# A change to a kernel

A Trainium2 kernel in raw Bass. Each change is traced through the code before it is run; then its result is given, and at the end why.

## The inputs

From the reference program:

~~~python
D_MODEL = 1024
BATCH = 1
SEQ = 128
DEPTH = 2
DEC_BATCH = 1
DEC_SEQ = 512
PAST_LEN = 128
GRID_W = 64
HEAD_DIM = 64
BLOCK = 128
ROPE_THETA = 10000.0
RET_HEADS = 4
RET_WIDTH = RET_HEADS * HEAD_DIM
GQA_HEADS = 4
GQA_KV_HEADS = 2
GQA_WIDTH = GQA_HEADS * HEAD_DIM
SSD_HEADS = 4
SSD_HEAD_DIM = 64
SSD_INNER = SSD_HEADS * SSD_HEAD_DIM
SSD_GROUPS = 2
SSD_STATE = 128
SSD_CONV = 3
SSD_CONV_DIM = SSD_INNER + 2 * SSD_GROUPS * SSD_STATE
SWA_HEADS = 4
SWA_KV_HEADS = 2
SWA_WIDTH = SWA_HEADS * HEAD_DIM
WINDOW = 128
MIX_WIDTH = RET_WIDTH + GQA_WIDTH + SSD_INNER + SWA_WIDTH
D_FF = -(-(8 * D_MODEL) // (3 * 256)) * 256
IN_SPLITS = (RET_WIDTH, RET_WIDTH, RET_WIDTH, RET_WIDTH,
             GQA_WIDTH, GQA_KV_HEADS * HEAD_DIM, GQA_KV_HEADS * HEAD_DIM,
             SSD_INNER, SSD_CONV_DIM, 2 * SSD_HEADS,
             SWA_WIDTH, SWA_KV_HEADS * HEAD_DIM, SWA_KV_HEADS * HEAD_DIM)
IN_WIDTH = sum(IN_SPLITS)
ALPHA = (2.0 * DEPTH) ** 0.25
~~~

The reference program's inputs, by name, type and shape:

~~~text
x_prompt: float32 [1, 128, 1024]
x_sample: float32 [1, 512, 1024]
cache_gqa_k: float32 [1, 2, 128, 2, 64]
cache_gqa_v: float32 [1, 2, 128, 2, 64]
cache_swa_k: float32 [1, 2, 128, 2, 64]
cache_swa_v: float32 [1, 2, 128, 2, 64]
state_ret: float32 [1, 2, 2, 4, 64, 64]
state_ssd: float32 [1, 2, 2, 4, 64, 128]
c: float32 [1, 1024]
c_ctx: float32 [1024]
ada_w: float32 [2, 1024, 6144]
ada_b: float32 [2, 6144]
w_in: float32 [2, 1024, 3080]
ret_decay: float32 [2, 2, 4]
ret_gn_g: float32 [2, 256]
gqa_q_norm: float32 [2, 64]
gqa_k_norm: float32 [2, 64]
ssd_conv_w: float32 [2, 3, 768]
ssd_conv_b: float32 [2, 768]
ssd_dt_bias: float32 [2, 2, 4]
ssd_a_log: float32 [2, 2, 4]
ssd_d: float32 [2, 4]
ssd_norm_g: float32 [2, 256]
swa_sink: float32 [2, 4]
w_out: float32 [2, 1024, 1024]
ln1_g: float32 [2, 1024]
ln1_b: float32 [2, 1024]
w_ffn_in: float32 [2, 1024, 5632]
w_ffn_out: float32 [2, 2816, 1024]
ln2_g: float32 [2, 1024]
ln2_b: float32 [2, 1024]
~~~

## The kernel

This version passes the check below. Parts that the changes do not touch are left out, as marked.

~~~python
from contextlib import ExitStack
import numpy as np
import concourse.bass as bass
from concourse import mybir
F32 = mybir.dt.float32
F32R = mybir.dt.float32r
ACT = mybir.ActivationFunctionType
ALU = mybir.AluOpType
AX = mybir.AxisListType.X
DM, DEPTH, HD, P = 1024, 2, 64, 128
CTX, LAT = 128, 512
TOK = CTX + LAT
NT = TOK // P
LT = LAT // P
CT = LT
KD = DM // P
# ... lines 17 to 22 stand in the diff
NMOD = 6 * DM // P
ALPHA = (2.0 * DEPTH) ** 0.25
SCALE = HD ** -0.5
NEG = -1.0e30
GRID = LAT + 3 * P
IN_SLABS = [("x", [(1792, 2048)], False), ("b", [(2048, 2304)], False), ("c", [(2304, 2560)], False),
            ("z", [(1536, 1792), (2560, 2568)], True), ("wq", [(2568, 2824)], True), ("wkv", [(2824, 3080)], True),
# ... lines 30 to 35 stand in the diff
ADA_GATE = KD // 2
RAW_COLS = KD * 264
GROUPS_BEFORE = [0]
for _, _, _tok in IN_SLABS:
    GROUPS_BEFORE.append(GROUPS_BEFORE[-1] + (NT if _tok else 4))
K_OUT = NIN
# ... lines 42 to 82 left out
def build(nc, x_prompt, x_sample, cache_gqa_k, cache_gqa_v, cache_swa_k, cache_swa_v, state_ret, state_ssd,
# ... lines 84 to 101 left out
    h_hi = fixed("h_hi", KD * TOK, F32R)[:].rearrange("p (k t) -> p k t", k=KD)
    h_lo = fixed("h_lo", KD * TOK, F32R)[:].rearrange("p (k t) -> p k t", k=KD)
# ... lines 104 to 111 left out
    mod = fixed("mod", NMOD * 2)[:].rearrange("p (m c) -> p m c", c=2)
    qk_gain = fixed("qk_gain", 384)
# ... lines 114 to 118 left out
    dec = fixed("dec", 5 * 12)[:].rearrange("p (i n) -> p i n", i=5)
# ... lines 120 to 137 left out
    g_qk = r0("g_qk", NT * 384).rearrange("p (t c) -> p t c", t=NT)
    g_v = r0("g_v", 6 * P).rearrange("p (t c) -> p t c", t=6)
    mix_s = r0("mix_s", NT * 256).rearrange("p (t c) -> p t c", t=NT)
# ... lines 141 to 168 left out
    mix_w = r3("mix_w", NT * 256).rearrange("p (t c) -> p t c", t=NT)
    mix_g = r3("mix_g", NT * 256).rearrange("p (t c) -> p t c", t=NT)
    mix_r = r3("mix_r", NT * 256).rearrange("p (t c) -> p t c", t=NT)
    rqT = r3("rqT", 2 * TOK).rearrange("p (j t) -> p j t", j=2)
    rkT = r3("rkT", 2 * TOK).rearrange("p (j t) -> p j t", j=2)
# ... lines 174 to 177 left out
    qkT = r3("qkT", 3 * 768).rearrange("p (j t) -> p j t", j=3)
    probs = r3("probs", 2 * TOK).rearrange("p (b c) -> p b c", b=2)
    pT = r3("pT", 2 * TOK).rearrange("p (b k q) -> p b k q", b=2, q=P)
# ... lines 181 to 187 stand in the diff
    r4b, _ = region(0)
    rsq = r4b("rsq", NT * 256).rearrange("p (t c) -> p t c", t=NT)
    rstat = r4b("rstat", 4 * 20).rearrange("p (i c) -> p i c", i=4)
    r4c, _ = region(0)
    toep_b = r4c("toep_b", GRID)
# ... lines 193 to 199 left out
    g_st = r7("g_st", 3 * 30).rearrange("p (i c) -> p i c", i=3)
# ... lines 201 to 219 left out
    hmid = r6("hmid", 2 * TOK).rearrange("p (b t) -> p b t", b=2)
# ... lines 221 to 224 left out
    def k_(name):
        lo, hi = CONST_AT[name]
        return cst[:, lo:hi]
    ident, ones, upper, lower = k_("ident"), k_("ones"), k_("upper"), k_("lower")
    ps = ctx.enter_context(nc.psum_tensor("ps", [P, 8 * 512], F32))[:]
    bank = [ps[:, 512 * b:512 * (b + 1)] for b in range(8)]
# ... lines 231 to 250 left out
    fm_turned = sem("fm_turned")
    fm_mid = sem("fm_mid")
    h_ready = sem("h_ready")
    in_done = sem("in_done")
    in_out = sem("in_out")
# ... lines 256 to 280 left out
    skip_ready = sem("skip_ready")
    ssd_gated = sem("ssd_gated")
    rms_act = sem("rms_act")
    mix_ready = sem("mix_ready")
    roped = sem("roped")
    g_normed = sem("g_normed")
    g_rms = sem("g_rms")
# ... lines 288 to 299 left out
    ret_d = sem("ret_dve")
    ret_a = sem("ret_act")
# ... lines 302 to 333 left out
    with nc.Block() as block:
# ... lines 335 to 347 left out
        def _(pe):
            pe.wait_ge(prow_in, 48)
            pe.transpose(bank[5][:, 0:16], crow, ident[0:16, 0:16]).then_inc(params_turned, 1)
# ... lines 351 to 382 left out
    with nc.Block() as block:
        @block.sync
        def _(sp):
# ... lines 386 to 440 left out
            for k in range(NIN):
                if k >= 2:
                    load_in(k)
                if k == 1:
                    sp.wait_ge(x_spilled, 16)
                    sp.wait_ge(h_ready, KD)
                if k == 2:
# ... lines 448 to 455 stand in the diff
            for m in range(KD):
                k = K_OUT + m
                load(k, slab(raw[k % 2], KD, P), out_v[:, bass.ds(l * KD, KD), m * P:(m + 1) * P])
                if m == 1:
                    sp.wait_ge(h_ready, 2 * KD)
                    sp.dma_start(x.rearrange("p t d -> p (t d)"), x_hold).then_inc(x_back, 16)
                    sp.dma_start(ln_gb[:, 0, :], lrow(ln1_g).to_broadcast([P, DM])).then_inc(ln_in[0], 16)
                    sp.dma_start(ln_gb[:, 1, :], lrow(ln1_b).to_broadcast([P, DM])).then_inc(ln_in[0], 16)
# ... lines 464 to 466 left out
            for part, nf in enumerate(FF_PARTS):
# ... lines 468 to 482 left out
                if part == 0:
                    sp.wait_ge(ln_out, NT)
                    sp.dma_start(ln_gb[:, 0, :], lrow(ln2_g).to_broadcast([P, DM])).then_inc(ln_in[1], 16)
                    sp.dma_start(ln_gb[:, 1, :], lrow(ln2_b).to_broadcast([P, DM])).then_inc(ln_in[1], 16)
# ... lines 487 to 517 left out
        def slab_read(eng, k):
            if k < NIN:
                return eng.wait_ge(in_done, GROUPS_BEFORE[k + 1])
# ... lines 521 to 529 left out
        def split_hi(eng, k, i=None, read=None, before=0):
            n, b = slab_size(k), k % 2
            if i is None:
                eng.wait_ge(raw_in[b], raw_count(k))
                if k >= 2:
                    slab_read(eng, k - 2)
            else:
                per_slab = raw_count(k + 2) - raw_count(k)
                eng.wait_ge(raw_in[b], i * (per_slab // 2) + raw_count(k))
                eng.wait_ge(read, i * 2 + before)
            eng.activation(w_hi[b][:, 0:n], raw[b][:, 0:n], ACT.Copy).then_inc(hi_ready, 1)
        def split_lo(eng, k, i=None):
            n, b = slab_size(k), k % 2
            eng.wait_ge(hi_ready, k + 1 if i is None else i + (k + 1))
            eng.tensor_tensor(w_lo[b][:, 0:n], raw[b][:, 0:n], w_hi[b][:, 0:n].bitcast(F32),
                              ALU.subtract).then_inc(lo_ready, 1)
# ... lines 546 to 559 left out
        def _(pe):
            freed = {}
            def take(b, by, value):
                if b in freed:
                    pe.wait_ge(*freed[b])
                freed[b] = (by, value)
# ... lines 566 to 569 left out
            pe.transpose(bank[3][:, 0:72], prow[:], ident[0:72, 0:72]).then_inc(params_turned, 1)
            def modulate(a, quarter, pair=None):
# ... lines 572 to 574 left out
                if quarter == 0:
                    landed = 16 * (a - ADA_IN + 1) if in_ff else 16 * (a // 2 + 1)
                    pe.wait_ge(ada_in[2 if in_ff else a % 2], landed if pair is None else pair * 16 + landed)
# ... lines 578 to 580 left out
                    pe.wait_ge(mod_ready, read if pair is None else pair + read)
# ... lines 582 to 588 left out
            def to_features(n, source):
                for k in range(KD):
                    i = n * KD + k
                    take(4 + k % 2, fm_mid, i + 1)
                    take(6 + k % 2, fm_mid, i + 1)
                    for t in range(LT):
                        pe.transpose(bank[4 + k % 2][:, t * P:(t + 1) * P], source(t, k), ident)
                    pe.transpose(bank[6 + k % 2][:, 0:P], source(CT, k), ident).then_inc(fm_turned, 1)
# ... lines 597 to 599 left out
            pe.wait_ge(h_ready, KD)
# ... lines 601 to 604 left out
            def project(k):
# ... lines 606 to 620 left out
                else:
                    for m in range(2):
                        for n in range(2):
                            take(g % 4, in_out, g + 1)
                            for q in range(KD):
                                cols, mc = slice(n * HALF, (n + 1) * HALF), slice(m * P, (m + 1) * P)
                                last = three(bank[g % 4][:, 0:HALF], wh[:, q, mc], wl[:, q, mc],
                                             h_hi[:, q, cols], h_lo[:, q, cols], q == 0, q == KD - 1)
                            last.then_inc(in_done, 1)
                            g += 1
                            modulate(k, 2 * m + n)
# ... lines 632 to 638 stand in the diff
                take(4 + m, st_ready, m + 1)
                for t in range(LT):
                    last = pe.transpose(bank[4 + m][:, t * P:(t + 1) * P], xbc[:, m, t * P:(t + 1) * P], ident)
                last.then_inc(ssd_turned, 1)
            take(4, st_ready, 5)
            for m in range(4):
                last = pe.transpose(bank[4][:, m * P:(m + 1) * P], xbc[:, m, CON:CON + P], ident)
            last.then_inc(ssd_turned, 1)
            take(5, st_ready, 6)
# ... lines 648 to 675 left out
            for t in range(NT):
# ... lines 677 to 692 left out
                if t < CT:
                    if t == 0:
                        pe.wait_ge(st_ready, 6 + 8)
                    take(3, y_out, t + 1)
# ... lines 697 to 700 left out
                take(4 + t % 2, y_out, t + 1)
                pe.wait_ge(pr_ready, 2 * (t + 1))
                for h in range(4):
                    for r in range(2):
# ... lines 705 to 711 stand in the diff
                for j in range(3):
                    take(4 + j, qk_ready, 4 * kind + j + 1)
                    for t in range(LT):
                        last = pe.transpose(bank[4 + j][:, t * P:(t + 1) * P], qkr[:, t, j * P:(j + 1) * P], ident)
                    last.then_inc(qk_turned, 1)
                take(7, qk_ready, 4 * kind + 4)
                for j in range(3):
                    pe.transpose(bank[7][:, j * P:(j + 1) * P], qkr[:, CT, j * P:(j + 1) * P], ident)
                pe.transpose(bank[7][:, 3 * P:4 * P], ck[kind][:], ident).then_inc(qk_turned, 1)
                pe.wait_ge(qk_ready, 4 * kind + 4)
                def scores(i):
# ... lines 723 to 729 left out
                    wide = key_count(name, t) > 4
# ... lines 731 to 734 left out
                    masked = [(tiles.index(o), m) for o, m in ((t - 1, "before"), (t + 1, "after"))
                              if name == "w" and t != CT and o in tiles]
# ... lines 737 to 771 left out
                for i in range(NI + 1):
                    if i < NI:
                        turn(i)
                    if i + 2 < NI:
# ... lines 776 to 781 stand in the diff
            last.then_inc(ret_k, 1)
            n_rs = 0
            pe.wait_ge(ret_qd, 4)
            for h in range(4):
                j, rows = h // 2, slice((h % 2) * HD, (h % 2 + 1) * HD)
                for kt in range(NT):
                    n_rs += 1
                    b = 5 + n_rs % 2
                    take(b, ret_p, n_rs)
# ... lines 791 to 797 left out
                    if kt == LT - 1:
                        for t in range(LT):
                            if h == 0 and t % 2 == 0:
                                take(t // 2, ret_norm, 1)
# ... lines 802 to 804 left out
                                          start=r == 0, stop=False)
                            for q in range(LT):
                                pe.wait_ge(ret_p, h * NT + q + 1)
# ... lines 808 to 813 stand in the diff
                pe.matmul(bank[2][:, h * HD:(h + 1) * HD], rctx[:, h, :],
                          r_v[:, CT, h * HD:(h + 1) * HD], start=True, stop=True).then_inc(ret_o, 1)
            pe.wait_ge(ret_kd, 2)
            take(7, ret_sto, 1)
            for r in range(2):
                for h in range(4):
                    last = pe.matmul(bank[7][0:HD, (4 * r + h) * HD:(4 * r + h + 1) * HD],
# ... lines 821 to 829 stand in the diff
                    b = j % 2
                    wh, wl = slab(w_hi[b], nk, P), slab(w_lo[b], nk, P)
                    if half == 0:
                        pe.wait_ge(lo_ready, k0 + j + 1 if i is None else i + (k0 + j + 1))
                    cols = slice(half * HALF, (half + 1) * HALF)
                    for q in range(nk):
                        if last_operand and i is None and j == half == 0 and q == nk - 1:
# ... lines 837 to 840 left out
                def turn_back(i, j):
                    ready, free = 2 * (n * KD + j + 1), n * KD + j + START
                    pe.wait_ge(back_ready, ready if i is None else i * 2 + ready)
                    pe.wait_ge(res_added, free if i is None else i + free)
                    for t in range(LT):
                        pe.transpose(bank[4][:, t * P:(t + 1) * P], back[:, j % 2, t * P:(t + 1) * P], ident)
                    pe.transpose(bank[5][:, 0:P], back[:, j % 2, LAT:TOK], ident).then_inc(back_turned, 1)
# ... lines 848 to 868 left out
            pe.wait_ge(h_ready, 3 * KD)
# ... lines 870 to 894 left out
        def _(ac):
            def act(out, in_, func=ACT.Copy, **kw):
                return ac.activation(out, in_, func, **kw)
# ... lines 898 to 918 stand in the diff
                ac.wait_ge(ret_d, 1)
                act(dec[:, 2, :], dec[:, 1, :], ACT.Ln).then_inc(ret_a, 1)
            ac.wait_ge(mod_ready, 1)
            middle(0, 0, KD)
            ac.wait_ge(x_spilled, 16)
            tok_out = {"z": None, "wq": w_qk[:, :, 0:256], "gq": g_qk[:, :, 0:256], "rv": r_v, "rg": r_g}
            def leave(k):
                name, _, tok = IN_SLABS[k]
                g = GROUPS_BEFORE[k]
                if tok:
                    for t in range(NT):
                        b = bank[g % 4]
                        ac.wait_ge(in_done, g + 1)
                        if name == "z":
                            act(z_act[:, t, :], b[:, 0:256], ACT.Silu)
                            last = act(dt_in[:, t * 8:(t + 1) * 8], b[:, 256:264])
                        elif name == "rg":
                            last = act(r_g[:, t, :], b[:, 0:256], ACT.Silu)
                        elif name in ("wkv", "gkv"):
                            qk, v = (w_qk, w_v) if name == "wkv" else (g_qk, g_v)
                            act(qk[:, t, 256:384], b[:, 0:P])
                            last = act(v[:, t, :], b[:, P:256])
                        else:
                            last = act(tok_out[name][:, t, :], b[:, 0:256])
                        last.then_inc(in_out, 1)
                        g += 1
                    return
                for m in range(2):
                    for half in range(2):
                        b = bank[g % 4]
                        ac.wait_ge(in_done, g + 1)
                        if name in ("rq", "rk"):
                            dst = (rqT if name == "rq" else rkT)[:, m, half * HALF:(half + 1) * HALF]
                            last = act(dst, b[:, 0:HALF])
                        else:
                            row = xbc_in[:, 2 * "xbc".index(name) + m, :]
                            if half == 0:
                                last = act(row[:, 1:1 + HALF], b[:, 0:HALF])
                            else:
                                act(row[:, 1 + HALF:1 + LAT], b[:, 0:LAT - HALF])
# ... lines 959 to 965 stand in the diff
                    log_gamma()
                if k == 2:
                    ac.wait_ge(pool_pads, 1)
                    ac.wait_ge(in_out, GROUPS_BEFORE[3])
                    for m in range(6):
                        act(xbc[:, m, 0:CON + P], xbc_in[:, m, 1:CON + P + 1], ACT.Identity,
                            scale=pcol[:, 48 + 6 + m:48 + 7 + m], bias=pcol[:, 66 + m:67 + m]).then_inc(conv_mid, 1)
                if k == 3:
# ... lines 974 to 978 left out
                    act(small[:, 3, :], small[:, 2, :], ACT.Exp, scale=-1.0).then_inc(sp_a, 1)
                if k == 4:
                    ac.wait_ge(sp_d, 2)
                    act(small[:, 5, :], small[:, 4, :], ACT.Ln).then_inc(sp_a, 1)
            ac.wait_ge(decays_dve, 1)
            for n, i in enumerate((10, 11, 12)):
                act(small[:, 13 + n, :], small[:, i, :], ACT.Exp).then_inc(decays_act, 1)
            for n in range(2 * NT):
# ... lines 987 to 989 left out
                act(seg, bank[1 + n % 2], ACT.Exp).then_inc(seg_exp, 1)
                if n == 0:
# ... lines 992 to 1009 stand in the diff
                    n, w = kind * NI + i, key_count("wg"[kind], t) * P
                    ac.wait_ge(nmax_ready, n + 1)
# ... lines 1012 to 1014 left out
                    ac.activation(probs[:, i % 2, 0:w], ps[:, b0:b0 + w], ACT.Exp, scale=SCALE,
                                  bias=rowsum[:, 0, t, h:h + 1],
                                  accum_out=rowsum[:, 1, t, h:h + 1]).then_inc(probs_ready, 1)
                    if kind == 0 and h == 3:
                        ac.wait_ge(sink_sum, t + 1)
                        act(rowsum[:, 3, t, :], rowsum[:, 2, t, :], ACT.Exp).then_inc(sink_exp, 1)
# ... lines 1021 to 1034 left out
            for r in range(2):
                for j in range(2):
                    lg = 8 + 2 * r + j
                    if r == 0:
                        act(rqd[:, r, j, :], k_("row"), ACT.Exp, scale=dec[:, 3, lg:lg + 1]).then_inc(ret_a, 1)
                    else:
                        act(rqd[:, r, j, :], k_("row"), ACT.Exp, scale=dec[:, 4, lg:lg + 1],
                            bias=dec513[:, j:j + 1]).then_inc(ret_a, 1)
            ac.wait_ge(ret_d, 3)
# ... lines 1044 to 1050 stand in the diff
            send(new_ret[0, bass.ds(l, 1)].rearrange("l r h d e -> d (l r h) e"),
                 rst_out[0:HD].rearrange("p (n e) -> p n e", n=8))
            ac.wait_ge(ret_d, 8)
# ... lines 1054 to 1061 stand in the diff
                        if k + 1 < K_ALL:
                            split_hi(ac, k + 1)
                    else:
                        split_hi(ac, k + 1, i, back_done, 2 * (n * KD + j) + START)
                    b = j % 2
                    tile = mod[:, gate + j, :] if i is None else mod[:, bass.ds(i + (gate + j), 1), :]
                    act(gates[:, b:b + 1, :] if i is not None else gates[:, b, :], tile).then_inc(gates_ready, 1)
                    ready = n * KD + j + 1
                    ac.wait_ge(gates_ready, ready if i is None else i + ready)
                    for half in range(2):
                        need = 2 * (n * KD + j) + half + 1
                        ac.wait_ge(back_done, need + START if i is None else i * 2 + (need + START))
                        src = bank[2 * b + half]
# ... lines 1075 to 1088 left out
            def layer_norm(n):
                ac.wait_ge(ln_d, 2 * n + 1)
                act(ln_r[:, 1, :], ln_r[:, 0, :], ACT.Ln).then_inc(ln_a, 1)
                ac.wait_ge(ln_a, 3 * n + 1)
                act(ln_r[:, 1, :], ln_r[:, 1, :], ACT.Exp, scale=-0.5).then_inc(ln_a, 1)
                ac.wait_ge(ln_d, 2 * n + 2)
                for t in range(NT):
                    last = act(x[:, t, :], x[:, t, :], ACT.Identity, scale=ln_r[:, 1, t:t + 1],
                               bias=ln_r[:, 2, t:t + 1])
# ... lines 1098 to 1103 left out
            for part, nf in enumerate(FF_PARTS):
                def one(i, j, k):
# ... lines 1106 to 1110 left out
                    def at_(v):
                        return v if i is None else i * 2 + v
                    for half in range(2):
                        cols = slice(half * HALF, (half + 1) * HALF)
                        ac.wait_ge(gate_done, at_(2 * f + half + 1))
# ... lines 1116 to 1129 left out
        def _(ve):
            steps = [0]
            def step(ins):
                steps[0] += 1
                ins.then_inc(dve_step, 1)
                ve.wait_ge(dve_step, steps[0])
            def tt(out, a, b, op=ALU.mult):
                return ve.tensor_tensor(out, a, b, op)
            def ts(out, a, s1, s2, op0, op1=ALU.bypass):
                return ve.tensor_scalar(out, a, s1, s2, op0, op1)
            def wide(ap, n):
                return ap.unsqueeze(len(ap.shape)).to_broadcast(list(ap.shape) + [n])
            ve.sem_inc(res_added, START)
            ve.sem_inc(act_ready, 2)
            ve.wait_ge(params_turned, 1)
            ve.tensor_copy(pcol[:], bank[3][:, 0:72]).then_inc(params_ready, 1)
            ve.wait_ge(params_ready, 1)
# ... lines 1147 to 1159 stand in the diff
                ve.wait_ge(ret_a, 1)
                ts(dec[:, 1, :], dec[:, 0, :], -1.0, 1.0, ALU.mult, ALU.add).then_inc(ret_d, 1)
                ve.wait_ge(ret_d, 1)
                step(ts(dec[:, 3, :], dec[:, 1, :], -1.0, None, ALU.add))
                step(tt(dec[:, 3, :], dec[:, 3, :], dec[:, 0, :], ALU.add))
                step(ve.reciprocal(dec[:, 4, :], dec[:, 1, :]))
                step(tt(dec[:, 3, :], dec[:, 3, :], dec[:, 4, :]))
                ve.wait_ge(ret_a, 2)
                step(tt(dec[:, 3, :], dec[:, 2, :], dec[:, 3, :], ALU.subtract))
                ts(dec[:, 4, :], dec[:, 3, :], -1.0, None, ALU.mult)
                ts(dec513[:], dec[:, 3, 10:12], LAT + 1.0, None, ALU.mult)
                ts(nsink[:], sink[:], -1.0, None, ALU.mult).then_inc(ret_d, 1)
            def modulated(a):
                m = 2 * KD + 2 * a
                ve.wait_ge(ada_used, a + 1)
# ... lines 1175 to 1181 stand in the diff
                if k == 0:
                    log_gamma()
                if k == 2:
                    ve.wait_ge(pool_pads, 1)
                    for m in range(6):
                        ve.wait_ge(conv_mid, m + 1)
                        acc = xbc[:, m, 0:CON + P]
                        step(ve.scalar_tensor_tensor(acc, xbc_in[:, m, 0:CON + P], pcol[:, 48 + m:49 + m], acc,
                                                     ALU.mult, ALU.add))
                        ve.scalar_tensor_tensor(acc, xbc_in[:, m, 2:CON + P + 2], pcol[:, 60 + m:61 + m], acc,
                                                ALU.mult, ALU.add).then_inc(conv_acc, 1)
                if k == 3:
                    ve.wait_ge(in_out, GROUPS_BEFORE[4])
                    step(tt(z.rearrange("p (t c) -> p t c", c=8), dt_in.rearrange("p (t c) -> p t c", c=8),
                            dt_bias[:].unsqueeze(1).to_broadcast([P, NT, 8]), ALU.add))
                    ve.scalar_tensor_tensor(az, z, -1.0, z, ALU.mult, ALU.max).then_inc(sp_d, 1)
                if k == 4:
                    ve.wait_ge(sp_a, 1)
                    ts(u, t_, 1.0, None, ALU.add).then_inc(sp_d, 1)
                    ve.wait_ge(sp_d, 2)
                if k == 5:
                    step(ts(small[:, 6, :], u, -1.0, None, ALU.add))
                    step(tt(small[:, 6, :], t_, small[:, 6, :], ALU.subtract))
# ... lines 1205 to 1207 left out
                    step(tt(small[:, 6, :], ln_u, small[:, 6, :], ALU.add))
                    step(ve.scalar_tensor_tensor(small[:, 8, :], z, 0.0, small[:, 6, :], ALU.max, ALU.add))
                    ve.scalar_tensor_tensor(small[:, 0, :].rearrange("p (t c) -> p t c", c=8),
# ... lines 1211 to 1217 stand in the diff
                               bank[4 + m].rearrange("p (t c) -> p t c", t=LT)).then_inc(st_ready, 1)
            ve.wait_ge(ssd_turned, 5)
            ve.tensor_copy(xb[:, CT, :], bank[4]).then_inc(st_ready, 1)
# ... lines 1221 to 1230 left out
            tt(small[:, 12, :], small[:, 11, :], small[:, 10, :], ALU.subtract).then_inc(decays_dve, 1)
# ... lines 1232 to 1235 left out
            for r in range(2):
                for t in ([0, 1, 2] if r == 0 else [3, 2, 1]):
# ... lines 1238 to 1242 left out
                    tt(hst[:, r, to, :], hst[:, r, to, :], bank[4 + n % 2][:, 0:256], ALU.add).then_inc(st_ready, 1)
# ... lines 1244 to 1247 left out
            for t in range(NT):
                ve.wait_ge(sc_done, t + 1)
                for r, mask in ((0, upper), (1, lower)):
                    tt(sm[:, r, :].rearrange("p (g q) -> p g q", g=2), bank[0][:, 0:256].rearrange("p (g q) -> p g q", g=2),
                       mask.unsqueeze(1).to_broadcast([P, 2, P])).then_inc(sm_ready, 1)
# ... lines 1253 to 1265 left out
                if t < CT:
                    step(tt(yi.rearrange("p (g d) -> p g d", d=HD), bank[3].rearrange("p (g d) -> p g d", d=HD),
                            wide(small[:, 13, t * 8:(t + 1) * 8], HD)))
                    step(tt(mix_s[:, t, :], yb, yi[:, 0:256], ALU.add))
                    tt(mix_s[:, t, :], mix_s[:, t, :], yi[:, 256:512], ALU.add).then_inc(y_out, 1)
# ... lines 1271 to 1276 stand in the diff
            step(tt(ssq, mix_s, mix_s))
            step(ve.tensor_reduce(small[:, 16, 0:NT], ssq, AX, ALU.add))
            ts(small[:, 16, 0:NT], small[:, 16, 0:NT], 1.0 / 256, 1e-6, ALU.mult, ALU.add).then_inc(ssd_gated, 1)
# ... lines 1280 to 1299 stand in the diff
                    ve.tensor_copy(qkT[:, j, 0:LAT], bank[4 + j]).then_inc(qk_ready, 1)
                ve.wait_ge(qk_turned, 4 * kind + 4)
                ve.tensor_copy(qkT[:, :, LAT:TOK], bank[7][:, 0:3 * P].rearrange("p (j t) -> p j t", j=3))
                ve.tensor_copy(qkT[:, 2, TOK:TOK + P], bank[7][:, 3 * P:4 * P]).then_inc(qk_ready, 1)
                mix = (mix_w, mix_g)[kind]
                def neg_max(i):
# ... lines 1306 to 1311 left out
                    if kind == 0:
                        ts(nm, rowsum[:, 4, t, h:h + 1], -SCALE, nsink[:, h:h + 1], ALU.mult, ALU.min
                           ).then_inc(nmax_ready, 1)
                        if h == 3:
                            ve.wait_ge(nmax_ready, n + 1)
                            tt(rowsum[:, 2, t, :], rowsum[:, 0, t, :], sink[:], ALU.add).then_inc(sink_sum, 1)
                    else:
                        ts(nm, rowsum[:, 4, t, h:h + 1], -SCALE, None, ALU.mult).then_inc(nmax_ready, 1)
# ... lines 1320 to 1343 left out
            tt(kexp, k_("kpos"), dec[:, 3, 0:8]).then_inc(ret_d, 1)
            ve.wait_ge(ret_a, 7)
            ve.wait_ge(ret_k, 1)
# ... lines 1347 to 1360 stand in the diff
                    if h >= 2 and kt == 0:
                        ve.wait_ge(ret_o, 2 * (h - 1))
# ... lines 1363 to 1373 stand in the diff
            ve.tensor_copy(flat, ps[:, 0:NT * 256]).then_inc(ret_norm, 1)
            ve.wait_ge(ret_norm, 1)
            step(ve.tensor_reduce(rstat[:, 0, :], grp, AX, ALU.add))
            step(ts(rstat[:, 0, :], rstat[:, 0, :], 1.0 / HD, None, ALU.mult))
            step(tt(grp, grp, wide(rstat[:, 0, :], HD), ALU.subtract))
            step(tt(rsq, r_o, r_o))
            step(ve.tensor_reduce(rstat[:, 1, :], rsq.rearrange("p t c -> p (t c)").rearrange("p (n d) -> p n d", d=HD),
                                  AX, ALU.add))
            ts(rstat[:, 1, :], rstat[:, 1, :], 1.0 / HD, 1e-5, ALU.mult, ALU.add).then_inc(ret_d, 1)
            ve.wait_ge(ret_a, 13)
# ... lines 1384 to 1390 stand in the diff
                    if i is not None or k + 1 < K_ALL:
                        split_lo(ve, k + 1, i)
                    need = n * KD + j + 1
                    ve.wait_ge(back_turned, need if i is None else i + need)
                    at_ = slice(j * P, (j + 1) * P) if i is None else bass.ds(i * P + j * P, P)
                    lat, con = x[:, 0:LT, at_], x[:, CT, at_]
                    ve.scalar_tensor_tensor(lat, lat, alpha, bank[4].rearrange("p (t c) -> p t c", t=LT),
                                            ALU.mult, ALU.add)
                    ve.scalar_tensor_tensor(con, con, alpha, bank[5][:, 0:P], ALU.mult, ALU.add).then_inc(res_added, 1)
# ... lines 1400 to 1405 left out
            def layer_norm(n, added):
# ... lines 1407 to 1414 left out
                ts(ln_r[:, 0, :], ln_mv[:, :, 1], 1e-5, None, ALU.add).then_inc(ln_d, 1)
# ... lines 1416 to 1423 left out
                for t in range(NT):
                    tt(x[:, t, :], x[:, t, :], ln_gb[:, 1, :], ALU.add).then_inc(ln_out, 1)
# ... lines 1426 to 1430 left out
            for part, nf in enumerate(FF_PARTS):
                def one(i, j, k):
                    split_lo(ve, k + 1, i)
                    f, b = first_ff + j, j % 2
                    def at_(v):
                        return v if i is None else i * 2 + v
                    for half in range(2):
                        cols = slice(half * HALF, (half + 1) * HALF)
                        ve.wait_ge(silu_ready, at_(2 * f + half + 3))
                        ve.wait_ge(up_done, at_(2 * f + half + 1 + START))
                        tt(act_[:, b, cols], sg[:, b, cols], bank[2 + half][:, 0:HALF]).then_inc(act_ready, 1)
                    ve.wait_ge(act_ready, at_(2 * f + 4))
                    hi, lo = ((a[:, j, :] if i is None else a[:, bass.ds(i + j, 1), :].rearrange("p o t -> p (o t)"))
                              for a in (a_hi, a_lo))
                    ts(hi, act_[:, b, :], 1.0, None, ALU.mult).then_inc(ahi_ready, 1)
                    ve.wait_ge(ahi_ready, f + 1 if i is None else i + (f + 1))
                    tt(lo, act_[:, b, :], hi.bitcast(F32), ALU.subtract).then_inc(alo_ready, 1)
                def modulated(pair, m):
                    used = ADA_BESIDE[part] + 1
                    ve.wait_ge(ada_used, pair + used if m is None else m // 2 + used)
                    col = bass.ds(pair * 2, 2) if m is None else slice(m, m + 2)
                    dst = mod[:, 5 * KD:6 * KD, :] if part == 0 else mod_next[:, (0, 0, KD + 2)[part]:2 * KD, :]
                    ts(dst[:, col, :], bank[6][:, 0:4].rearrange("p (m c) -> p m c", c=2), 1.0, None, ALU.mult
                       ).then_inc(mod_ready, 1)
# ... lines 1455 to 1475 left out
        def _(po):
            steps = [0]
            def step(ins):
                steps[0] += 1
                ins.then_inc(pool_step, 1)
                po.wait_ge(pool_step, steps[0])
            def tt(out, a, b, op=ALU.mult):
                return po.tensor_tensor(out, a, b, op)
            def wide(ap, n):
                return ap.unsqueeze(len(ap.shape)).to_broadcast(list(ap.shape) + [n])
# ... lines 1486 to 1488 left out
            po.wait_ge(dt_ready, 1)
            po.wait_ge(conv_acc, 6)
            po.wait_ge(st_ready, 5)
            dt8 = small[:, 8, :].rearrange("p (t c) -> p t c", t=NT)
            x_part = xb[:, :, 0:256].rearrange("p t (h d) -> p t h d", d=HD)
            for r in range(2):
                tt(xdt[:, r].rearrange("p t (h d) -> p t h d", d=HD), x_part,
                   wide(dt8[:, :, 4 * r:4 * r + 4], HD)).then_inc(xdt_ready, 1)
            po.wait_ge(decays_act, 3)
            to_end = small[:, 15, :].rearrange("p (t c) -> p t c", t=NT)
            for r in range(2):
                po.wait_ge(xdt_ready, r + 1)
                if r:
                    po.wait_ge(upd_done, 4)
                tt(xw.rearrange("p t (h d) -> p t h d", d=HD), xdt[:, r].rearrange("p t (h d) -> p t h d", d=HD),
                   wide(to_end[:, :, 4 * r:4 * r + 4], HD)).then_inc(xw_ready, 1)
            n = 0
            for t in range(NT):
                for r, mask in ((0, k_("slower")), (1, k_("supper"))):
                    n += 1
                    if n > 2:
                        po.wait_ge(seg_done, n - 2)
                    tt(dam[:, r, :].rearrange("p (h q) -> p h q", h=4), mask.unsqueeze(1).to_broadcast([P, 4, P]),
                       wide(small[:, 0, t * 8 + r * 4:t * 8 + r * 4 + 4], P)).then_inc(dam_ready, 1)
            po.wait_ge(y_done, NT)
            tt(xdt[:, 0].rearrange("p t (h d) -> p t h d", d=HD), x_part,
               wide(skip_d[:].unsqueeze(1).to_broadcast([P, NT, 4]), HD)).then_inc(skip_ready, 1)
            def rope(kind, qk, out):
                for t in range(NT):
                    if t or kind:
                        po.wait_ge(roped, kind * NT + t)
                    q_in = qk[:, t, 0:256].rearrange("p (g j d) -> p g j d", g=2, j=2)
                    q_out = out[:, t, 0:256].rearrange("p (j g d) -> p g j d", g=2, j=2)
                    if t == CT:
                        po.tensor_copy(q_out, q_in)
                        po.tensor_copy(out[:, t, 256:384], qk[:, t, 256:384]).then_inc(roped, 1)
# ... lines 1525 to 1529 left out
                    for s in range(2):
                        tt(rot[:, :, :, s, :], xin[:, :, :, 1 - s, :],
                           sin[:, :, s, :].unsqueeze(1).to_broadcast([P, 6, 2, HD // 4]))
                    step(tt(rope_b.rearrange("p (h d) -> p h d", h=6), qk[:, t, :].rearrange("p (h d) -> p h d", h=6),
                            cos.unsqueeze(1).to_broadcast([P, 6, HD])))
                    ra = rope_a[:, 0:256].rearrange("p (g j d) -> p g j d", g=2, j=2)
                    rb = rope_b[:, 0:256].rearrange("p (g j d) -> p g j d", g=2, j=2)
# ... lines 1537 to 1543 stand in the diff
            rope(1, g_qk, qkr)
            for n in range(4):
                po.wait_ge(ret_a, 3 + n)
                r, j = n // 2, n % 2
                tt(rqd[:, r, j, :], rqd[:, r, j, :], rqT[:, j, 0:LAT]).then_inc(ret_qd, 1)
# ... lines 1549 to 1574 left out
~~~

## The check

Each version is built for the chip and then run in the instruction-level simulator with its race detector on. The run must end, and the outputs must be finite and agree with the reference within bounds. A version can fail by a data race, a semaphore race, a deadlock, NaN or inf, wrong values, a read of memory that it has not written, or a refusal by the build. The simulator fills memory that was never written with NaN and refuses most reads of bytes that still belong to an earlier tile.

## Change 1, to the kernel above

~~~diff
--- before.py
+++ after.py
@@ -17,6 +17,7 @@
 HALF = TOK // 2
 GRID_W = 64
 THETA = 10000.0
+MIX_ORDER = [2, 3, 4, 5, 6, 7, 0, 1]
 DFF = -(-(8 * DM) // (3 * 256)) * 256
 NFF = DFF // P
 IN_W = 3080
@@ -30,6 +31,7 @@
             ("gq", [(1024, 1280)], True), ("gkv", [(1280, 1536)], True), ("rq", [(0, 256)], False),
             ("rk", [(256, 512)], False), ("rv", [(512, 768)], True), ("rg", [(768, 1024)], True)]
 NIN = len(IN_SLABS)
+BEFORE_SSD = 6
 FF_PARTS = [8, 8, 6]
 ADA_FIRST = KD
 ADA_IN = 3 * KD // 2
@@ -181,7 +183,7 @@
     rowsum = r3("rowsum", 5 * 4 * NT).rearrange("p (i t h) -> p i t h", i=5, h=4)
     r4, at4 = region(after3)
     rqd = r4("rqd", 2 * 2 * LAT).rearrange("p (r j t) -> p r j t", r=2, j=2)
-    toep = r4("toep", GRID)
+    toep = r4("toep", 2 * GRID).rearrange("p (b c) -> p b c", b=2)
     rctx = r4("rctx", 4 * P).rearrange("p (h q) -> p h q", h=4)
     rpT = r4("rpT", 2 * LT * LAT).rearrange("p (b k q) -> p b k q", b=2, k=LT)
     r_o = r4("r_o", NT * 256).rearrange("p (t c) -> p t c", t=NT)
@@ -448,8 +450,8 @@
                     sp.dma_start(hrow.rearrange("p (r g n) -> p r g n", r=2, g=2),
                                  state_ssd[0, bass.ds(l, 1)].rearrange("l r (g h) p n -> (l h p) r g n", g=2)
                                  ).then_inc(ssd_rows, 16)
-                if k == 8:
-                    sp.wait_ge(mix_ready, 1)
+                if k == BEFORE_SSD:
+                    sp.wait_ge(skip_ready, 1)
                 if k >= 1:
                     load_ada(k)
             out_v = w_out.rearrange("l (k p) c -> p (l k) c", p=P)
@@ -632,7 +634,7 @@
             def project_all(ks):
                 for k in ks:
                     project(k)
-            project_all(range(0, 8))
+            project_all(range(BEFORE_SSD))
             pe.wait_ge(conv_out, 4)
             pe.wait_ge(ssd_rows, 16)
             for m in range(4):
@@ -705,7 +707,7 @@
                         last = pe.matmul(bank[4 + t % 2][:, h * HD:(h + 1) * HD], pr[:, r, h * P:(h + 1) * P],
                                          xdt[:, r, t, h * HD:(h + 1) * HD], start=r == 0, stop=r == 1)
                 last.then_inc(y_done, 1)
-            project_all(range(8, NIN))
+            project_all(range(BEFORE_SSD, NIN))
             for kind in range(2):
                 name = "wg"[kind]
                 pe.wait_ge(roped, NT * (kind + 1))
@@ -776,6 +778,16 @@
                         scores(i + 2)
                     if i > 0:
                         values(i - 1)
+            mixes = [mix_r, mix_g, mix_s, mix_w]
+            def mix_turned(*ks):
+                for k in ks:
+                    i = KD + MIX_ORDER.index(k)
+                    take(3, h_ready, i + 1)
+                    take(4, h_ready, i + 1)
+                    for t in range(NT):
+                        last = pe.transpose(ps[:, 3 * 512 + t * P:3 * 512 + (t + 1) * P],
+                                            mixes[k // 2][:, t, (k % 2) * P:(k % 2 + 1) * P], ident)
+                    last.then_inc(fm_turned, 1)
             take(4, ret_kd, 2)
             for j in range(2):
                 last = pe.transpose(bank[4][:, j * P:(j + 1) * P], rkT[:, j, LAT:TOK], ident)
@@ -808,6 +820,10 @@
                                 last = pe.matmul(out, rpT[:, h % 2, q, t * P:(t + 1) * P],
                                                  r_v[:, q, h * HD:(h + 1) * HD], start=False, stop=q == LT - 1)
                         last.then_inc(ret_o, 1)
+                if h:
+                    if h == 1:
+                        pe.wait_ge(mix_ready, 1)
+                    mix_turned(2 * h, 2 * h + 1)
                 if h == 0:
                     take(2, ret_norm, 1)
                 pe.wait_ge(ret_p, (h + 1) * NT)
@@ -821,9 +837,8 @@
                                      kd[:, r, h * HD:(h + 1) * HD], r_v[:, CT, h * HD:(h + 1) * HD],
                                      start=True, stop=True)
             last.then_inc(ret_st, 1)
-            mixes = [mix_r, mix_g, mix_s, mix_w]
             pe.wait_ge(mix_ready, 4)
-            to_features(1, lambda t, k: mixes[k // 2][:, t, (k % 2) * P:(k % 2 + 1) * P])
+            mix_turned(0, 1)
             pe.wait_ge(h_ready, 2 * KD)
             def back_product(n, k0, nk, src_h, src_l, last_operand=None):
                 def group(i, j, half):
@@ -898,21 +913,23 @@
             def send(out, in_):
                 ac.dma_start(out, in_).then_inc(out_sent, 16)
             ac.sem_inc(silu_ready, 2)
-            split_hi(ac, 0)
             def middle(n, shift, scale):
                 for k in range(KD):
                     i, b = n * KD + k, k % 2
                     ac.wait_ge(fm_turned, i + 1)
                     if i >= 2:
                         ac.wait_ge(h_ready, i - 1)
-                    if shift is None:
-                        act(hmid[:, b, 0:LAT], bank[4 + b])
-                        act(hmid[:, b, LAT:TOK], bank[6 + b][:, 0:P]).then_inc(fm_mid, 1)
-                    else:
-                        act(hmid[:, b, 0:LAT], bank[4 + b], ACT.Identity,
-                            scale=mod[:, scale + k, 0:1], bias=mod[:, shift + k, 0:1])
-                        act(hmid[:, b, LAT:TOK], bank[6 + b][:, 0:P], ACT.Identity,
-                            scale=mod[:, scale + k, 1:2], bias=mod[:, shift + k, 1:2]).then_inc(fm_mid, 1)
+                    act(hmid[:, b, 0:LAT], bank[4 + b], ACT.Identity,
+                        scale=mod[:, scale + k, 0:1], bias=mod[:, shift + k, 0:1])
+                    act(hmid[:, b, LAT:TOK], bank[6 + b][:, 0:P], ACT.Identity,
+                        scale=mod[:, scale + k, 1:2], bias=mod[:, shift + k, 1:2]).then_inc(fm_mid, 1)
+                    if n == 0 and k == 3:
+                        split_hi(ac, 0)
+            def to_h(*ks):
+                for k in ks:
+                    i = KD + MIX_ORDER.index(k)
+                    ac.wait_ge(fm_turned, i + 1)
+                    act(h_hi[:, k, :], ps[:, 3 * 512:3 * 512 + TOK]).then_inc(fm_mid, 1)
             def log_gamma():
                 ac.wait_ge(params_in, 16 * PARAM_DMAS)
                 act(dec[:, 0, :], decay[:], ACT.Exp).then_inc(ret_a, 1)
@@ -959,7 +976,7 @@
                                 last = act(row[:, CON + 1:CON + 1 + P], b[:, LAT - HALF:HALF])
                         last.then_inc(in_out, 1)
                         g += 1
-            for k in range(8):
+            for k in range(BEFORE_SSD):
                 split_hi(ac, k + 1)
                 leave(k)
                 if k == 0:
@@ -992,18 +1009,22 @@
                     ac.wait_ge(st_ready, 14)
                     ac.dma_start(new_ssd[0, bass.ds(l, 1)].rearrange("l r (g h) p n -> (l h p) r g n", g=2),
                                  sst_out.rearrange("p (r g n) -> p r g n", r=2, g=2)).then_inc(sst_sent, 16)
+            split_hi(ac, BEFORE_SSD + 1)
+            leave(BEFORE_SSD)
             ac.wait_ge(ssd_gated, 1)
             act(small[:, 17, 0:NT], small[:, 16, 0:NT], ACT.Ln).then_inc(rms_act, 1)
             ac.wait_ge(rms_act, 1)
             act(small[:, 18, 0:NT], small[:, 17, 0:NT], ACT.Exp, scale=-0.5).then_inc(rms_act, 1)
-            ac.wait_ge(mix_ready, 1)
-            for k in range(8, NIN):
+            for k in range(BEFORE_SSD + 1, NIN):
                 split_hi(ac, k + 1)
+                if k == BEFORE_SSD + 2:
+                    ac.wait_ge(mix_ready, 1)
                 leave(k)
-            ac.wait_ge(g_rms, 1)
-            act(g_st[:, 1, :], g_st[:, 0, :], ACT.Ln).then_inc(g_rms, 1)
-            ac.wait_ge(g_rms, 2)
-            act(g_st[:, 2, :], g_st[:, 1, :], ACT.Exp, scale=-0.5).then_inc(g_rms, 1)
+                if k == 9:
+                    ac.wait_ge(g_rms, 1)
+                    act(g_st[:, 1, :], g_st[:, 0, :], ACT.Ln).then_inc(g_rms, 1)
+                    ac.wait_ge(g_rms, 2)
+                    act(g_st[:, 2, :], g_st[:, 1, :], ACT.Exp, scale=-0.5).then_inc(g_rms, 1)
             for kind in range(2):
                 def softmax(i):
                     t, h = items[i]
@@ -1044,7 +1065,10 @@
             act(kexp, kexp, ACT.Exp).then_inc(ret_a, 1)
             for h in range(4):
                 ac.wait_ge(ret_d, 4 + h)
-                act(toep, toep, ACT.Exp).then_inc(ret_a, 1)
+                act(toep[:, h % 2, :], toep[:, h % 2, :], ACT.Exp).then_inc(ret_a, 1)
+                if h == 2:
+                    to_h(2, 3)
+            to_h(4, 5, 6, 7)
             ac.wait_ge(ret_st, 1)
             act(rst_out[0:HD], bank[7][0:HD, :]).then_inc(ret_sto, 1)
             ac.wait_ge(ret_sto, 1)
@@ -1054,8 +1078,7 @@
             act(rstat[:, 2, :], rstat[:, 1, :], ACT.Ln).then_inc(ret_a, 1)
             ac.wait_ge(ret_a, 12)
             act(rstat[:, 3, :], rstat[:, 2, :], ACT.Exp, scale=-0.5).then_inc(ret_a, 1)
-            ac.wait_ge(mix_ready, 4)
-            middle(1, None, None)
+            to_h(0, 1)
             def come_back(n, k0, gate):
                 def one(i, j, k):
                     if i is None:
@@ -1147,13 +1170,19 @@
             ts(pcol[:, 8:16], pcol[:, 8:16], 1.0, None, ALU.add)
             step(ts(pcol[:, 32:40], pcol[:, 32:40], 1.0, None, ALU.add))
             tt(mod[:, 0:16, :], mod_next, wide(pcol[:, 0:16], 2), ALU.add).then_inc(mod_ready, 1)
-            split_lo(ve, 0)
             def split_h(n):
                 for k in range(KD):
                     i, b = n * KD + k, k % 2
                     ve.wait_ge(fm_mid, i + 1)
                     step(ve.tensor_copy(h_hi[:, k, :], hmid[:, b, :]))
                     tt(h_lo[:, k, :], hmid[:, b, :], h_hi[:, k, :].bitcast(F32), ALU.subtract).then_inc(h_ready, 1)
+                    if n == 0 and k == 4:
+                        split_lo(ve, 0)
+            def low_part(*ks):
+                for k in ks:
+                    ve.wait_ge(fm_mid, KD + MIX_ORDER.index(k) + 1)
+                    tt(h_lo[:, k, :], ps[:, 3 * 512:3 * 512 + TOK], h_hi[:, k, :].bitcast(F32), ALU.subtract
+                       ).then_inc(h_ready, 1)
             split_h(0)
             ve.wait_ge(x_spilled, 16)
             def log_gamma():
@@ -1175,7 +1204,7 @@
                 tt(mod[:, m:m + 2, :], bank[6][:, 0:4].rearrange("p (m c) -> p m c", c=2),
                    wide(pcol[:, m:m + 2], 2), ALU.add).then_inc(mod_ready, 1)
             z, az, t_, u, ln_u = (small[:, i, :] for i in (1, 2, 3, 4, 5))
-            for k in range(8):
+            for k in range(BEFORE_SSD):
                 if k > 0:
                     modulated(k - 1)
                 split_lo(ve, k + 1)
@@ -1211,7 +1240,7 @@
                                             small[:, 8, :].rearrange("p (t c) -> p t c", c=8), -1.0,
                                             small[:, 9, 0:8].unsqueeze(1).to_broadcast([P, NT, 8]),
                                             ALU.mult, ALU.mult).then_inc(dt_ready, 1)
-            modulated(7)
+            modulated(BEFORE_SSD - 1)
             for m in range(4):
                 ve.wait_ge(ssd_turned, m + 1)
                 ve.tensor_copy(xb[:, 0:LT, m * P:(m + 1) * P],
@@ -1271,6 +1300,7 @@
                 else:
                     ve.tensor_copy(mix_s[:, t, :], yb).then_inc(y_out, 1)
                     ve.wait_ge(y_out, NT)
+            split_lo(ve, BEFORE_SSD + 1)
             ve.wait_ge(skip_ready, 1)
             step(tt(mix_s, mix_s, xdt[:, 0], ALU.add))
             step(tt(mix_s, mix_s, z_act))
@@ -1280,20 +1310,21 @@
             ve.wait_ge(rms_act, 2)
             step(tt(mix_s, mix_s, wide(small[:, 18, 0:NT], 256)))
             tt(mix_s, mix_s, norm_g[:].unsqueeze(1).to_broadcast([P, NT, 256])).then_inc(mix_ready, 1)
-            for k in range(8, NIN):
-                if k > 8:
-                    modulated(k - 1)
+            for k in range(BEFORE_SSD + 1, NIN):
+                modulated(k - 1)
                 split_lo(ve, k + 1)
                 if k == 8:
+                    ve.wait_ge(in_out, GROUPS_BEFORE[8])
                     flat = g_qk.rearrange("p t c -> p (t c)").rearrange("p (n d) -> p n d", d=HD)
                     step(tt(gsq, g_qk, g_qk))
                     step(ve.tensor_reduce(g_st[:, 0, :], gsq.rearrange("p t c -> p (t c)").rearrange(
                         "p (n d) -> p n d", d=HD), AX, ALU.add))
                     ts(g_st[:, 0, :], g_st[:, 0, :], 1.0 / HD, 1e-6, ALU.mult, ALU.add).then_inc(g_rms, 1)
+                if k == 10:
+                    ve.wait_ge(g_rms, 3)
+                    step(tt(flat, flat, wide(g_st[:, 2, :], HD)))
+                    tt(g_qk, g_qk, qk_gain[:].unsqueeze(1).to_broadcast([P, NT, 384])).then_inc(g_normed, 1)
             modulated(NIN - 1)
-            ve.wait_ge(g_rms, 3)
-            step(tt(flat, flat, wide(g_st[:, 2, :], HD)))
-            tt(g_qk, g_qk, qk_gain[:].unsqueeze(1).to_broadcast([P, NT, 384])).then_inc(g_normed, 1)
             for kind in range(2):
                 for j in range(3):
                     ve.wait_ge(qk_turned, 4 * kind + j + 1)
@@ -1347,14 +1378,22 @@
             for r in range(2):
                 ve.scalar_tensor_tensor(heads(kd[:, r, :]), heads(bank[4][:, 0:256]), SCALE,
                                         wide(kexp[:, 4 * r:4 * r + 4], HD), ALU.mult, ALU.mult).then_inc(ret_kd, 1)
+            def distances(h):
+                at_ = toep[:, h % 2, :]
+                if h:
+                    ve.wait_ge(ret_a, 7 + h)
+                ts(at_, k_("dist"), 0.0, dec[:, 3, h:h + 1], ALU.max, ALU.mult)
+                step(ts(toep_b, k_("dist"), 0.0, dec[:, 3, 4 + h:5 + h], ALU.min, ALU.mult))
+                tt(at_, at_, toep_b, ALU.subtract).then_inc(ret_d, 1)
+            distances(0)
             for h in range(4):
                 if h:
                     ve.wait_ge(ret_p, h * NT)
-                ts(toep, k_("dist"), 0.0, dec[:, 3, h:h + 1], ALU.max, ALU.mult)
-                step(ts(toep_b, k_("dist"), 0.0, dec[:, 3, 4 + h:5 + h], ALU.min, ALU.mult))
-                tt(toep, toep, toep_b, ALU.subtract).then_inc(ret_d, 1)
+                if h < 3:
+                    distances(h + 1)
+                gamma = toep[:, h % 2, :]
                 ve.wait_ge(ret_a, 8 + h)
-                step(tt(toep[:, 3 * P:4 * P], toep[:, 3 * P:4 * P], ident, ALU.add))
+                step(tt(gamma[:, 3 * P:4 * P], gamma[:, 3 * P:4 * P], ident, ALU.add))
                 for kt in range(NT):
                     n = h * NT + kt + 1
                     ve.wait_ge(ret_s, n)
@@ -1363,11 +1402,13 @@
                     src = bank[5 + n % 2]
                     if kt < CT:
                         ve.scalar_tensor_tensor(rpT[:, h % 2, kt, :], src, SCALE,
-                                                toep[:, 3 * P - kt * P:3 * P - kt * P + LAT],
+                                                gamma[:, 3 * P - kt * P:3 * P - kt * P + LAT],
                                                 ALU.mult, ALU.mult).then_inc(ret_p, 1)
                     else:
-                        ve.scalar_tensor_tensor(rctx[:, h, :], src[:, 0:P], SCALE, toep[:, 3 * P:4 * P],
+                        ve.scalar_tensor_tensor(rctx[:, h, :], src[:, 0:P], SCALE, gamma[:, 3 * P:4 * P],
                                                 ALU.mult, ALU.mult).then_inc(ret_p, 1)
+                if h:
+                    low_part(2 * h, 2 * h + 1)
             ve.wait_ge(ret_o, 8)
             flat = r_o.rearrange("p t c -> p (t c)")
             grp = flat.rearrange("p (n d) -> p n d", d=HD)
@@ -1384,7 +1425,7 @@
             step(tt(grp, grp, wide(rstat[:, 3, :], HD)))
             step(tt(r_o, r_o, gn_g[:].unsqueeze(1).to_broadcast([P, NT, 256])))
             tt(mix_r, r_o, r_g).then_inc(mix_ready, 3)
-            split_h(1)
+            low_part(0, 1)
             ve.wait_ge(x_back, 16)
             def add_back(n, k0, alpha):
                 def one(i, j, k):
@@ -1537,7 +1578,7 @@
                     tt(q_out, ra, rb, ALU.add)
                     tt(out[:, t, 256:384], rope_a[:, 256:384], rope_b[:, 256:384], ALU.add).then_inc(roped, 1)
             po.wait_ge(mix_ready, 1)
-            po.wait_ge(in_out, GROUPS_BEFORE[8])
+            po.wait_ge(in_out, GROUPS_BEFORE[BEFORE_SSD])
             rope(0, w_qk, qkr)
             po.wait_ge(g_normed, 1)
             po.wait_ge(qk_turned, 4)
~~~

### Trace

1. Hunks in order.
 - Constants: `MIX_ORDER`, `BEFORE_SSD = 6`.
 - `toep` becomes [P, 2, GRID], 896 more floats in `r4`.
 - SP: `mix_ready` 1 at k=8 becomes `skip_ready` 1 at k=6.
 - PE: projections split 0-5 / 6-11; `mix_turned` (banks 3 and 4, `fm_turned`, `h_ready`) runs in retention heads 1-3 and again for 0,1, replacing `to_features(1)`.
 - ACT: `split_hi(0)` moves into `middle`; `to_h` replaces `middle(1)`; slabs 6, 7 leave after SSD; g_rms work moves to k=9; `toep` exp uses two halves.
 - DVE: `split_lo(0)` moves; `low_part` replaces `split_h(1)`; projection loop shifted; g_qk norm at k=8/10; `distances` one head ahead.
 - Pool: `in_out` wait uses `GROUPS_BEFORE[6]`.

2. `MIX_ORDER.index`: k=2..7 give 0..5, k=0,1 give 6,7. PE turns 2,3 / 4,5 / 6,7 / 0,1; ACT and DVE take the same sequence. `fm_turned`, `fm_mid` and `h_ready` each go from 8 to 16, one per k. The later n=2 pass expects 16 of each, and has it. `mixes` moves before its first use, and k//2 = 1, 2, 3, 0 is the old mapping.

3. Slab splits. ACT makes 1..6 in the first loop, 7 explicitly, then 8..12 for k=7..11. DVE does the same. `modulated` runs 0..4 in the loop, 5 explicitly, 6..10 in the second loop, then 11. No slab or modulation is missed or doubled. Slab 12 is `K_OUT`.

4. Does moving slab 0 block? ACT splits it after middle k=3, which needs `h_ready` 2. DVE at k=4 waits `hi_ready` 1, which ACT has already issued. PE needs `lo_ready` only after `h_ready` KD. The guard `n == 0` keeps it to one execution. No cycle.

5. Around SSD. PE enters project(6) with slab 6 already split (`lo_ready` 7) and `modulated(5)` already issued. SP issues slab 6, then waits `skip_ready`, which Pool gives after `y_done` 5. DVE meets `split_lo(7)` only after its own y_out work, so it does not hold up `y_done`. ACT is past its exps, so `split_hi(7)` gets raw slab 7 once SP proceeds. `leave(6)` needs project(6), which needs ada 6, loaded after `skip_ready`. Then ACT serves `ssd_gated`. DVE reaches `modulated(6)` after `mix_ready`; PE may stop in modulate(7) until then, and nothing ahead of that DVE point needs slab 7's groups. The chain closes.

6. Buffer safety. `split_hi(7)` waits `in_done` for slab 5, the previous user of half 1; `split_lo(7)` follows it through `hi_ready` 8. Slabs 6 and 7 leave into `g_qk` and `g_v`, which formerly held live values through SSD, so these cannot be SSD scratch. ACT now puts `mix_ready` ahead of `leave(8)`, the first write into `rqT`. Rope(0) reads slabs 4 and 5, covered by `GROUPS_BEFORE[6]`.

7. The early ada load: may it overwrite something DVE still uses between `skip_ready` and `mix_ready`, such as `ssq` or `xdt`? The region layout and `load_ada` are left out. The printed lines neither show an alias nor exclude one, so it stays an unresolved risk.

8. g_qk normalization. DVE at k=8 first waits `in_out` for slabs 0-7, so `gsq` reads finished data. It has issued `split_lo(9)` before that, so ACT's k=9 can finish. ACT after `leave(9)` waits `g_rms` 1, gives 2, waits 2, gives 3. DVE at k=10 waits 3. Its `split_lo(11)` needs ACT's k=10, which comes after those increments anyway. `flat` is bound at k=8 and still the g_qk view at k=10. No cycle.

9. `toep` halves. `distances(0)` gives `ret_d` 4, ACT exp gives `ret_a` 8. At h=0 DVE calls `distances(1)`, waits `ret_a` 8, writes half 1, gives 5. At h=1 it waits `ret_p` 5, so all reads of half 0 are complete before `distances(2)` writes it; `ret_a` 9 is exp(1). At h=2, `ret_p` 10 frees half 1. `toep_b` reuse: the earlier subtraction gave `ret_d`, ACT waited on it before the exp, and DVE waits that exp, so the reuse is ordered. Inside `distances` the `step` on the second product precedes the subtraction. Final `ret_d` is 7 and the rstat increment makes 8, as ACT expects; `ret_a` is 11, then 12 and 13.

10. Retention deadlock, h=1. PE issues all five scores and the value matmuls, then transposes k=2. For k=3 it waits `h_ready` 9. DVE has issued `distances(2)` (`ret_d` 6) before its h=1 products, so ACT reaches exp(2) and `to_h(2, 3)`. ACT raises `fm_mid` 9, DVE `low_part(2)` raises `h_ready` 9, PE turns k=3. At h=2 DVE issues `distances(3)` before `low_part(4, 5)`, so ACT passes exp(3) into `to_h(4, ...)`. At h=3, `low_part(6, 7)` precedes DVE's `ret_o` 8; PE turns 6 and 7 before its context product, then reaches `ret_st`, which ACT awaits only after `to_h(7)`. DVE's `ret_o` 2 and 4 waits concern heads 0 and 1, already finished by PE. Nothing cycles.

11. Banks. Five 128-column transposes cover bank 3 and the first quarter of bank 4, each output inside one bank. Retention outputs are five 256-column pieces in banks 0-2, scores in 5 and 6, state in 7. Bank 4's previous reader is covered by `take(4, ret_kd, 2)` being followed at the new take. Bank 3's attention users precede `ret_p`, which PE already waited. ACT reads, raises `fm_mid`, then DVE reads, then PE takes by `h_ready`; the three never meet. The Trainium skill's PSUM page says different engines must be kept apart by bank and quadrant, and this chain does that.

12. Source data. `mix_ready` 1 covers only `mix_s`. What covers `mix_g` and `mix_w`? The printed output names in the DVE attention section are completed ahead of retention `ret_p`, which PE waits before h=1's turn; the write lines themselves are left out. `toep_b` takes 896 floats at region offset 0 and `rsq` plus `rstat` 1360, while `g_qk` and `g_v` alone occupy 2688 before `mix_s` in r0. If r0 has the same base, `mix_s` survives to heads 2 and 3.

13. h_hi is overwritten early. Its last readers are the input projections; ACT waited `in_done` for all of them in `leave(11)`. h_lo writes follow `fm_mid`. ACT writes F32R from PSUM, and DVE subtracts with one PSUM input and one SBUF input, both legal. x returns only after `h_ready` 16. SP's `load` for out slabs 0 and 1 comes before that wait.

14. Space grows 3584 bytes per partition in `r4`; the total cannot be formed.

15. The riskiest visible access is the bank 3/4 sharing, closed by `take(3, h_ready, i + 1)` and `low_part`'s `fm_mid` wait. The early ada load and the `r4` growth remain unseen. No printed line leads to a failure, so a pass is forecast.

Verdict before the run: it passes the check (chance of passing: 77 in 100).

### Result

The version passed the check.

## Why change 1 passed

A near version deadlocked:

~~~text
DeadlockException: Deadlock detected!
simulate(): machine quiescent with 15 timeline(s) still parked — deadlock:
  Core 0: DVE waits for ACT, ACT waits for DVE.
  The program has branches, so an instruction said to be still to come may never run.
  Core 0: DVE is stuck at I-7286 (TensorTensor, kernel.py:1158): fm_mid (Sem121) is 8 and must be >=
~~~

From that version to this one:

~~~diff
--- before.py
+++ after.py
@@ -1067,5 +1067,7 @@
                 ac.wait_ge(ret_d, 4 + h)
                 act(toep[:, h % 2, :], toep[:, h % 2, :], ACT.Exp).then_inc(ret_a, 1)
-            to_h(2, 3, 4, 5, 6, 7)
+                if h == 2:
+                    to_h(2, 3)
+            to_h(4, 5, 6, 7)
             ac.wait_ge(ret_st, 1)
             act(rst_out[0:HD], bank[7][0:HD, :]).then_inc(ret_sto, 1)
~~~

The tightest place is the ring DVE, ACT, PE in the retention loop. At h=1 DVE runs `distances(2)`, which raises `ret_d` to 6, then its products, then `low_part(2, 3)`, whose first wait is `fm_mid` 9. Only `to_h` supplies that.

ACT can pass `ac.wait_ge(ret_d, 4 + h)` for h=2, because it needs 6. It cannot pass h=3, which needs 7, until DVE runs `distances(3)` at h=2, after `low_part(2, 3)`. `if h == 2:` / `to_h(2, 3)` puts the supply between those two waits.

`to_h(3)` itself needs PE's second turn, which waits `h_ready` 9 from `low_part(2)`; DVE gives that without further help. Later, `distances(3)` precedes `low_part(4, 5)`, so ACT leaves the loop and serves `to_h(4, 5, 6, 7)`.

The near version had all six after the loop. ACT then stood at `ret_d` 7 while DVE stood at `fm_mid`. The message says DVE and ACT wait for each other, with `fm_mid` at 8 on a TensorTensor, which matches the `tensor_tensor` of `low_part`. The required value is cut off; the code gives 9. ACT's own wait is not printed and follows from the code. The deciding rule comes from the code: each engine takes its waits in program order, and a needed increment must stand before any wait of its supplier that only work behind the needing engine's own wait can meet.

The trace in hindsight. The forecast was right. Step 10 decided it: it follows `ret_d` 6, `to_h(2, 3)`, `fm_mid` 9, `h_ready` 9, then `distances(3)` before `low_part(4, 5)`. Step 9's counts (`ret_d` 7 then 8, `ret_a` 11 to 13) recount correctly.

Step 7 on the early ada load and step 12 on where the mix writes and regions lie rested on left-out lines, as did step 14's space total. The pass settles them for the build and the simulator only; a chip was not run. Step 15 named the bank 3/4 sharing as the riskiest access, while the near version shows that the placement of `to_h(2, 3)` was just as fragile.

To carry over. When work on one engine is interleaved into a loop that another engine runs one iteration ahead, write out each engine's waits in program order and check that every awaited increment stands before any wait of its supplier that only work behind the awaiting engine's own wait can meet. Here, that means `fm_mid` 9 must be issued before ACT waits for `ret_d` 7.
